# A change to a kernel

A Trainium2 kernel in raw Bass. Each change is traced through the code before it is run; then its result is given, and at the end why.

## The inputs

From the reference program:

~~~python
D_MODEL = 1024
BATCH = 1
SEQ = 256
DEPTH = 1
DEC_BATCH = 8
DEC_SEQ = 1
PAST_LEN = 1024
PAGE_SIZE = 128
N_META = 16
H_A = 4
DK_A = 128
DV_A = 128
CONV_W = 4
CHUNK = 64
H_F = 8
HD_F = 64
Q_BLOCK = 128
N_EXP = 32
TOP_K = 4
D_EXP = D_MODEL
SWIGLU_LIMIT = 7.0
SWIGLU_ALPHA = 1.702
MOE_BLOCK = 128
EPS = 1e-6
QK_A = H_A * DK_A
VW_A = H_A * DV_A
QKV_A = 2 * QK_A + VW_A
W_F = H_F * HD_F
IN_COLS = (QKV_A, VW_A, H_A, H_A, W_F, W_F, W_F, H_F, D_MODEL, D_MODEL)
D_IN = sum(IN_COLS)
kernel_name = 'hybrid_gdn_fox_moe_step'
_drawn_inputs = setup_inputs
def setup_inputs(seed: int = 0) -> dict:
    key = jax.random.key(seed)
    ks = iter(jax.random.split(key, 40))
    def nrm(shape, scale):
        return jax.random.normal(next(ks), shape, jnp.float32) * scale
    L = DEPTH
    n_pages = PAST_LEN // PAGE_SIZE
    n_used = DEC_BATCH * n_pages
    n_pool = n_used + n_used // 4
    page_table = jax.random.permutation(next(ks), n_pool)[:n_used].reshape(DEC_BATCH, n_pages).astype(jnp.int32)
    dt = jnp.exp(jax.random.uniform(next(ks), (L, H_A), jnp.float32, minval=np.log(1e-3), maxval=np.log(1e-1)))
    return dict(
        x_prompt=nrm((BATCH, SEQ, D_MODEL), 1.0),
        x_sample=nrm((DEC_BATCH, DEC_SEQ, D_MODEL), 1.0),
        cache_k=nrm((L, n_pool, PAGE_SIZE, H_F, HD_F), 1.0),
        cache_v=nrm((L, n_pool, PAGE_SIZE, H_F, HD_F), 1.0),
        cache_logf=jax.nn.log_sigmoid(2.0 + nrm((L, n_pool, PAGE_SIZE, H_F), 0.5)),
        state_delta=nrm((L, DEC_BATCH, H_A, DK_A, DV_A), DK_A ** -0.5),
        state_conv=nrm((L, DEC_BATCH, CONV_W - 1, QKV_A), 1.0),
        page_table=page_table,
        meta_tokens=nrm((N_META, D_MODEL), 1.0),
        g_mix=1.0 + nrm((L, D_MODEL), 0.02),
        w_in=nrm((L, D_MODEL, D_IN), D_MODEL ** -0.5),
        conv_w=nrm((L, CONV_W, QKV_A), CONV_W ** -0.5),
        a_log=jnp.log(jax.random.uniform(next(ks), (L, H_A), jnp.float32, minval=1.0, maxval=16.0)),
        dt_bias=dt + jnp.log(-jnp.expm1(-dt)),
        norm_a=1.0 + nrm((L, DV_A), 0.02),
        qn_g=1.0 + nrm((L, HD_F), 0.02),
        kn_g=1.0 + nrm((L, HD_F), 0.02),
        b_forget=2.0 + nrm((L, H_F), 0.5),
        p_a=nrm((L, VW_A, D_MODEL), VW_A ** -0.5),
        p_f=nrm((L, W_F, D_MODEL), W_F ** -0.5),
        w_o=nrm((L, D_MODEL, D_MODEL), D_MODEL ** -0.5),
        g_ffn=1.0 + nrm((L, D_MODEL), 0.02),
        w_router=nrm((L, D_MODEL, N_EXP), D_MODEL ** -0.5),
        b_router=nrm((L, N_EXP), 0.01),
        w_gate=nrm((L, N_EXP, D_MODEL, D_EXP), D_MODEL ** -0.5),
        b_gate=nrm((L, N_EXP, D_EXP), 0.01),
        w_up=nrm((L, N_EXP, D_MODEL, D_EXP), D_MODEL ** -0.5),
        b_up=nrm((L, N_EXP, D_EXP), 0.01),
        w_down=nrm((L, N_EXP, D_EXP, D_MODEL), D_EXP ** -0.5),
        b_down=nrm((L, N_EXP, D_MODEL), 0.01),
    )
def setup_inputs(seed=0):
    import zlib
    import numpy as np
    out = dict(_drawn_inputs(seed))
    spreads = {}
    factors = {'qn_g': 3.331,
     'b_gate': 8.0,
     'b_up': 23.435,
     'b_down': 8.0,
     'norm_a': 2.672,
     'b_router': 3.218}
    for name, (base, spread) in spreads.items():
        noise = np.random.default_rng([zlib.crc32(name.encode()), seed]).standard_normal(out[name].shape)
        drawn = base * np.exp(spread * noise) if base else spread * noise
        out[name] = __import__('jax').numpy.asarray(drawn.astype(out[name].dtype))
    for name, factor in factors.items():
        out[name] = (out[name] * factor).astype(out[name].dtype)
    return out
~~~

## The kernel

This version passes the check below. Parts that the changes do not touch are left out, as marked.

~~~python
import concourse.bass as bass
from concourse import mybir
from contextlib import ExitStack
F32 = mybir.dt.float32
I32 = mybir.dt.int32
U32 = mybir.dt.uint32
ALU = mybir.AluOpType
ACT = mybir.ActivationFunctionType
AX = mybir.AxisListType
P = 128
D = 1024
KT = D // P
NP = 272
NS = 8
NMETA = 16
T = NP + NS
HA = 4
HF = 8
# ... lines 19 to 22 left out
NEXP = 32
# ... lines 24 to 34 left out
NLAST = T - 2 * P
COUNT = [P, P, NLAST]
# ... lines 37 to 48 left out
class Steps:
    def __init__(self, eng, sem, base=0):
        self.eng, self.sem, self.n, self.base = eng, sem, 0, base
    def step(self, ins):
        ins.then_inc(self.sem, 1)
        self.n += 1
        return ins
    def settle(self):
        self.eng.wait_ge(self.sem, self.base + self.n)
    def link(self, ins):
        self.step(ins)
        self.settle()
def spread(ap, axis, n):
    a = ap.unsqueeze(axis)
    return a.to_broadcast([*a.shape[:axis], n, *a.shape[axis + 1:]])
# ... lines 64 to 66 left out
def build(nc, i, o, ctx, stop):
    S = Sems(nc)
# ... lines 69 to 71 left out
    bank = [ctx.enter_context(nc.psum_tensor(f"bank{n}", [P, 512], F32)) for n in range(8)]
    def ps(n, parts, *dims):
        size = 1
        for d in dims:
            size *= d
        a = bank[n][0:parts, 0:size]
        if len(dims) == 2:
            a = a.rearrange("p (a b) -> p a b", a=dims[0])
        if len(dims) == 3:
            a = a.rearrange("p (a b c) -> p a b c", a=dims[0], b=dims[1])
        return a
# ... lines 83 to 89 left out
    ident = sb("ident", [P, P])
    ones = sb("ones", [P, P])
    tri = sb("tri", [P, P])
    tris = sb("tris", [P, P])
# ... lines 94 to 99 left out
    dest = sb("dest", [P, 3, NEXP, 2])
# ... lines 101 to 109 left out
    qk = sb("qk", [P, 8, T], c=mix)
# ... lines 111 to 165 left out
    with nc.Block() as block:
        @block.sync
        def _(sp):
# ... lines 169 to 184 left out
            sp.dma_start(bias16[:, 8:16], i["b_forget"].to_broadcast([P, HF])).then_inc(S["bias_in"], 16)
            sp.dma_start(ea[:, :], i["a_log"].to_broadcast([P, HA])).then_inc(S["alog_in"], 16)
            for half in range(2):
                sp.dma_start(gq[64 * half:64 * half + 64, 0:1], i["qn_g"].rearrange("a d -> d a")).then_inc(S["gq_in"], 16)
                sp.dma_start(gq[64 * half:64 * half + 64, 1:2], i["kn_g"].rearrange("a d -> d a")).then_inc(S["gq_in"], 16)
# ... lines 190 to 217 left out
        def _(pool):
# ... lines 219 to 224 left out
            nc.gpsimd.memset(ones[:, :], 1.0).then_inc(S["consts"], 1)
# ... lines 226 to 241 left out
        def _(act):
# ... lines 243 to 276 left out
            def store(dst, src, kind, name):
                evac_wait(act, kind, name)
                act.dma_start(dst.rearrange("t h d -> t (h d)"), src).then_inc(S["rows_stored"], 16)
# ... lines 280 to 287 left out
            def conv_silu(part):
                act.wait_ge(S["conv_done"], part + 1)
# ... lines 290 to 364 left out
        def _(pe):
# ... lines 366 to 416 left out
            def conv_rows(part):
                evac_wait(pe, "proj", f"A{4 * part + 3}")
# ... lines 419 to 499 left out
        def _(dve):
# ... lines 501 to 511 left out
            for q in range(4):
                dve.wait_ge(S["xT_full"], q + 1)
                k0, c0 = 4 * (q % 2), P * (q // 2)
                tt(hT[:, k0:k0 + 4, c0:c0 + P], ps(q, P, 4, P), spread(gmix[:, k0:k0 + 4], 2, P), ALU.mult).then_inc(S["hT_done"], 1)
            dve.wait_ge(S["xT_full"], 5)
            src = ps(4, P, KT, 64)
            tt(hT[:, :, 2 * P:T], src[:, :, 0:NLAST], spread(gmix[:, :], 2, NLAST), ALU.mult).then_inc(S["hT_done"], 1)
            def squares(src):
                tt(sq[:, :, :], src, src, ALU.mult).then_inc(S["sq_done"], 1)
# ... lines 521 to 531 left out
            def small_columns():
# ... lines 533 to 546 left out
                stt(sm[:, :, 4:8], sm[:, :, 4:8], -1.0, spread(ea[:, :], 1, 4), ALU.mult, ALU.mult).then_inc(S["sm_logs"], 1)
            full_wait(dve, "v", "cw")
            src = ps(bank_of("v", "cw"), P, 12, 28)
            nc.vector.tensor_copy(cwt[:, :, :], src)
            for c in range(12):
                ins = nc.vector.tensor_copy(xs[:, c, :, 0:3], src[:, c, 4:28].rearrange("p (b w) -> p b w", w=3))
            ins.then_inc(S["v_evac"], 1)
            def convolve(part):
                evac_wait(dve, "proj", f"A{4 * part + 3}")
                for w in range(4):
                    for c in range(4 * part, 4 * part + 4):
                        if w == 0:
                            ins = ts(co[:, c, 0:NP], xe[:, c, 0:NP], cwt[:, c, 0:1], None, ALU.mult)
                        else:
                            ins = stt(co[:, c, 0:NP], xe[:, c, w:w + NP], cwt[:, c, w:w + 1], co[:, c, 0:NP], ALU.mult, ALU.add)
                    me.link(ins)
                q = slice(4 * part, 4 * part + 4)
                me.link(tt(xsw[:, q], xs[:, q], spread(cwt[:, q, 0:4], 2, NS), ALU.mult))
                nc.vector.tensor_reduce(co[:, q, NP:T], xsw[:, q], AX.X, ALU.add).then_inc(S["conv_done"], 1)
# ... lines 566 to 579 left out
            squares(qk[:, 0:4])
# ... lines 581 to 583 left out
            for c in range(4):
                normalize(qk[:, c], f"nq{c}", gq[:, 0:1], 8 + c)
            evac_wait(dve, "proj", "k3")
            squares(qk[:, 4:8])
            for c in range(4):
                normalize(qk[:, 4 + c], f"nk{c}", gq[:, 1:2], 12 + c)
# ... lines 590 to 608 left out
    cB = cut(HF * NP).rearrange("p (h n) -> p h n", h=HF)
# ... lines 610 to 619 left out
    U = [sb(f"U{c}", [P, 4, P], c=blk2) for c in range(2)]
# ... lines 621 to 639 left out
    ncT = sb("ncT", [HF, NP], c=blk2)
    mx = sb("mx", [P, 2, 3], c=blk2)
    ls = sb("ls", [P, 2, 3], c=blk2)
    rfx = sb("rfx", [P, HF, NS, NPAGE], c=blk2)
# ... lines 644 to 646 left out
    vT = sb("vT", [P, 4, NS], c=blk2)
    s32 = sb("s32", [P, 6, 4, NS], c=blk2)
# ... lines 649 to 654 left out
    pn, mall, lrec, snb, m1 = (m64[:, n] for n in range(5))
# ... lines 656 to 666 left out
    stage4 = [a[:, 0:256].rearrange("p (n h b) -> p n h b", n=NPAGE, h=HF) for a in stage]
    vsum = [a[:, :, :].rearrange("p a b -> p (a b)") for a in (Tm[1], U[0])]
    ident4 = xorf[:, 0:32]
    cM = [a[:, 256:512].rearrange("p (a b) -> p a b", a=2) for a in stage]
    cM16 = [xorf[0:16, 64 + 16 * a:80 + 16 * a] for a in range(2)]
    SB, PC, OB, VB = 6, 2, 3, 6
    with nc.Block() as block:
# ... lines 674 to 678 left out
        def fcopy(act, h):
            act.wait_ge(S["fT_full"], h + 1)
            t_, bk = pT[h % 2], bank[PC]
            nc.scalar.activation(t_[:, 0:416], bk[:, 0:416], ACT.Copy)
            nc.scalar.activation(t_[0:16, 416:432], bk[0:16, 416:432], ACT.Copy).then_inc(S["fcopy"], 1)
# ... lines 684 to 690 left out
        def _(sp):
# ... lines 692 to 698 left out
            sp.dma_start(cB, c_dram.rearrange("(o h) n -> o h n", o=1).to_broadcast([P, HF, NP])).then_inc(S["cB_in"], 16)
            with sp.Fori(1, NS // 2) as b2:
# ... lines 701 to 713 left out
        def _(pool):
            for c in range(3):
                n = CHUNKS[c][1]
                nc.gpsimd.tensor_copy(U[c][0:n], spread(ident[0:n, 0:n], 1, 4)).then_inc(S["U_set"], 1)
                nc.gpsimd.tensor_copy(Tm[c][0:n], spread(ident[0:n, 0:n], 1, 4)).then_inc(S["U_set"], 1)
            for c in range(3):
# ... lines 720 to 722 left out
                nc.gpsimd.tensor_tensor(Kr[c][0:n], Kr[c][0:n], spread(kd[0:n, c], 2, P), ALU.mult).then_inc(S["Kr_Vb"], 1)
                nc.gpsimd.tensor_tensor(Vb[c][0:n], Vb[c][0:n], spread(sm[0:n, c, 0:4], 2, P), ALU.mult).then_inc(S["Kr_Vb"], 1)
# ... lines 725 to 732 left out
            def biased_mask(h):
                if h >= 2:
                    pool.wait_ge(S["biased"], h - 1)
                nc.gpsimd.tensor_tensor(cM[h % 2], cB[:, h, 0:256].rearrange("p (a b) -> p a b", a=2), spread(nmask[:, :], 1, 2), ALU.add)
                nc.gpsimd.tensor_tensor(cM16[h % 2], cB[0:16, h, 256:NP], nmask[0:16, 0:16], ALU.add).then_inc(S["cM"], 1)
            pool.wait_ge(S["cB_in"], 16)
            pool.wait_ge(S["stage_zero"], 1)
            for h in range(HF):
# ... lines 741 to 749 left out
        def _(act):
# ... lines 751 to 754 left out
            def rows(c):
# ... lines 756 to 760 left out
            for c, (c0, n) in enumerate(CHUNKS):
# ... lines 762 to 767 left out
                if c == 0:
                    rows(0)
# ... lines 770 to 776 left out
                if c == 0:
                    rows(1)
                    rows(2)
            act.wait_ge(S["states"], 1)
            nc.scalar.activation(Xs[:, :], bank[3][:, 64:128], Copy).then_inc(S["Xs"], 1)
            for lv in range(7):
                for c, (c0, n) in enumerate(CHUNKS):
# ... lines 784 to 786 left out
            for c, (c0, n) in enumerate(CHUNKS):
# ... lines 788 to 793 left out
            nc.scalar.activation(pn, pn, Exp).then_inc(S["s_exp"], 1)
# ... lines 795 to 800 left out
            def values_sum(half):
                act.wait_ge(S["vslot3_used"], 2 * half + 2)
                nc.scalar.activation(vsum[half], ps(VB, P, 512), Copy).then_inc(S["vsum"], 1)
            for h in range(HF + 2):
# ... lines 805 to 808 left out
                if h >= HF:
# ... lines 810 to 827 left out
        def _(pe):
            mm, tr = nc.tensor.matmul, nc.tensor.transpose
            def rows(c):
# ... lines 831 to 834 left out
                for h in range(HA):
                    tr(bank[b][0:n, P * h:P * h + P], co[:, 4 + h, c0:c0 + n], ident[:, :])
                    last = tr(bank[b + 1][0:n, P * h:P * h + P], co[:, 8 + h, c0:c0 + n], ident[:, :])
                last.then_inc(S["rows_full"], 1)
            def states(b0, b1):
                for b in range(b0, b1):
                    for h in range(HA):
                        rhs = co[:, 0:8, NP + b].rearrange("p (e h) -> p h e", e=2)[:, h]
# ... lines 843 to 845 left out
            for c, (c0, n) in enumerate(CHUNKS):
                b0 = 4 * (c % 2)
                if c == 1:
                    for r in range(3):
                        rows(r)
# ... lines 851 to 862 left out
            b7 = bank[7][0:HF, P:P + NP]
            pe.wait_ge(S["prep_used"], 2)
            for s, (s0, n) in enumerate(CHUNKS):
                for t in range(s + 1):
                    m = CHUNKS[t][1]
                    last = mm(b7[:, s0:s0 + n], lf[t], (tri if t == s else ones)[0:m, 0:n], start=t == 0, stop=t == s)
# ... lines 869 to 873 left out
            for lv in range(7):
                for c, (c0, n) in enumerate(CHUNKS):
# ... lines 876 to 884 left out
                for c, (c0, n) in enumerate(CHUNKS):
# ... lines 886 to 893 left out
            def scores(h, qt):
# ... lines 895 to 899 left out
                last = mm(dst, qk[hp:hp + 64, j, q0:q0 + nq], qk[hp:hp + 64, 4 + j, 0:nk], start=True, stop=True)
                if qt == 2:
                    last.then_inc(S["fs_full"], 1)
            def delta_rows(v):
# ... lines 904 to 906 left out
                for b in range(4):
                    last = mm(ps(7, P, 4, P)[:, b], s32[:, 3, h, 4 * q + b:4 * q + b + 1].to_broadcast([P, P]), ident[:, :],
                              start=True, stop=True)
                last.then_inc(S["deltas"], 1)
            def values(b):
                pe.wait_ge(S["staged"], b + 1)
                if b == 4:
                    pe.wait_ge(S["vsum"], 1)
                for n in range(NPAGE):
                    slot = 2 * (b % 2) + n // 4
                    if n % 4 == 0:
                        if (b, slot) == (7, 2):
                            pe.wait_ge(S["vslot2_last"], 64)
                        else:
                            pe.wait_ge(S[f"vslot{slot}_in"], (b // 2 + 1) * 64)
                    a = n % 4
                    last = mm(bank[VB][32 * a:32 * a + 32, :], stage[b % 2][:, 32 * n:32 * n + 32], kc[:, slot, n % 4],
# ... lines 924 to 929 stand in the diff
                    pe.wait_ge(S["orr"], c)
                mm(ps(7, P, T), ones[:, :], sq2, start=True, stop=True).then_inc(S["osum"], 1)
            for c in range(3):
                pe.wait_ge(S[f"U{c}"], levels(c))
            pe.wait_ge(S["ex_lf"], 1)
            flat = "p h b n -> p (h b n)"
            b0 = ps(SB, P, 512)
            mm(b0, lows, lfc[:, :, :, :].rearrange(flat), start=True, stop=False)
            mm(b0, ones[:, :], rfx[:, :, :, :].rearrange(flat), start=False, stop=False)
            mm(b0.rearrange("p (x n) -> p x n", n=NPAGE), ones[0:NS, :],
               spread(ex8[:, 0:8, :].rearrange("p h b -> p (h b)"), 2, NPAGE), start=False, stop=True).then_inc(S["sbias_full"], 1)
            mm(bank[7][:, 0:192], ones[0:NS, :], ex8[:, :, :].rearrange("p x b -> p (x b)"), start=True, stop=True
               ).then_inc(S["sbc_full"], 1)
            for c, (c0, n) in enumerate(CHUNKS):
# ... lines 944 to 966 left out
                if c == 0:
                    pe.wait_ge(S["m1"], 1)
                    tr(bank[6][0:64, 0:P], m1, ident[:, :]).then_inc(S["m1T"], 1)
                    pe.wait_ge(S["bge"], 1)
                    for v in range(4):
                        last = tr(bank[7][:, NLAST * v:NLAST * v + NLAST], vr[0:NLAST, 2, P * v:P * v + P],
                                  ident[0:NLAST, 0:NLAST])
                    last.then_inc(S["vT_full"], 1)
                elif c == 1:
                    pe.wait_ge(S["mdiag"], 1)
                    mm(bank[6][:, 0:64], ones[0:64, :], mdiag, start=True, stop=True).then_inc(S["mB"], 1)
            pe.wait_ge(S["vT"], 1)
            mm(bank[7][:, 0:32], ones[:, :], s32[:, 0].rearrange("p h b -> p (h b)"), start=True, stop=True).then_inc(S["qk_sums"], 1)
            pe.wait_ge(S["oT"], 3)
            pe.wait_ge(S["scan_S"], 3)
            for h in range(HF + 2):
                g = h - 2
                if g >= 0:
                    p_, t_, bk = pr[g % 2], pT[g % 2], bank[PC]
# ... lines 986 to 988 left out
                    tr(bk[:, 0:128], p_[:, 0:128], ident[:, :])
                    tr(bk[:, 128:256], p_[:, 128:256], ident[:, :])
                    tr(bk[:, 272:400], p_[:, 256:384], ident[:, :])
                    tr(bk[:, 256:272], p_[0:16, 384:512], ident[0:16, 0:16])
                    tr(bk[:, 400:416], p_[0:16, 512:640], ident[0:16, 0:16])
                    tr(bk[0:16, 416:432], p_[0:16, 640:656], ident[0:16, 0:16]).then_inc(S["fT_full"], 1)
                if h < HF:
# ... lines 996 to 1000 left out
                if h == 1:
                    pe.wait_ge(S["lsum"], 1)
                    mm(bank[6][:, 0:64], ones[:, :], lsum, start=True, stop=True).then_inc(S["lB"], 1)
                elif 2 <= h < 6:
                    if h == 2:
                        pe.wait_ge(S["sample_o"], 1)
                    delta_rows(2 * h - 4)
                elif 6 <= h < 8:
                    if h == 6:
# ... lines 1010 to 1015 stand in the diff
                if g >= 0:
                    pe.wait_ge(S["fcopy"], g + 1)
                    j, hp = g // 2, 64 * (g % 2)
                    if j:
                        pe.wait_ge(S["fout"], j)
                    ob = bank[OB]
                    hs = slice(64 * g, 64 * g + 64)
                    mm(ob[hp:hp + 64, 0:NP], vr[:, 0, hs], t_[:, 0:NP], start=True, stop=False)
                    mm(ob[hp:hp + 64, P:NP], vr[:, 1, hs], t_[:, 272:416], start=False, stop=False)
                    last = mm(ob[hp:hp + 64, 256:NP], vr[0:16, 2, hs], t_[0:16, 416:432], start=False, stop=True)
                    if g % 2:
                        last.then_inc(S["fo_full"], 1)
# ... lines 1028 to 1038 stand in the diff
            tt, ts, stt, cp = nc.vector.tensor_tensor, nc.vector.tensor_scalar, nc.vector.scalar_tensor_tensor, nc.vector.tensor_copy
            red = nc.vector.tensor_reduce
            me.step(tt(lows, ones[:, :], tri[:, :], ALU.subtract))
            me.step(ts(nmask[:, :], tris[:, :], -1e30, None, ALU.mult))
            me.link(tt(iota_i[:, :], iota_i[:, :], part_i[:, :], ALU.bitwise_xor))
            me.step(cp(xorf, iota_i[:, :]))
            me.step(nc.vector.memset(mx[:, :, :], 0.0))
            me.link(nc.vector.memset(ls[:, :, :], 1.0))
            for c, (c0, n) in enumerate(CHUNKS):
# ... lines 1048 to 1050 left out
                me.link(cp(Gc[0:n, c], G))
                r_, d_ = raw[0:n, :, 0:n], dec[0:n, :, 0:n]
                dve.wait_ge(S["EGB"], c + 1)
                me.link(tt(r_, GB[0:n], spread(Gc[0:n, c], 2, n), ALU.subtract))
# ... lines 1055 to 1060 left out
                me.link(tt(d_, d_, spread(lows[0:n, 0:n], 1, 4), ALU.mult))
                tt(Am[c][0:n], d_, spread(sm[0:n, c, 0:4], 2, n), ALU.mult).then_inc(S[f"A{c}_set"], 1)
                dve.wait_ge(S["decT"], c + 1)
                me.link(tt(r_, r_, QK, ALU.mult))
                tt(PT[c][0:n, :, 0:n], r_, spread(tri[0:n, 0:n], 1, 4), ALU.mult).then_inc(S["prep_used"], 1)
                tt(co[:, 0:4, c0:c0 + n], co[:, 0:4, c0:c0 + n], EGB[:, :, 0:n], ALU.mult).then_inc(S["qg_done"], 1)
                me.link(stt(nbe[0:n, c], nbe[0:n, c], -1.0, sm[0:n, c, 0:4], ALU.mult, ALU.mult))
            def off_blocks(c, n, lv):
                stt(Em[c][0:n], spread(xorf[0:n, 0:n], 1, 4), float(2 << lv), Am[c][0:n], ALU.is_lt, ALU.mult
                    ).then_inc(S[f"E{c}"], 1)
            for c, (c0, n) in enumerate(CHUNKS):
# ... lines 1072 to 1074 left out
            ts(ncT[:, :], bank[7][0:HF, P:P + NP], -1.0, None, ALU.mult).then_inc(S["ncT"], 1)
            for lv in range(7):
                for c, (c0, n) in enumerate(CHUNKS):
# ... lines 1078 to 1081 left out
                for c, (c0, n) in enumerate(CHUNKS):
# ... lines 1083 to 1091 left out
            me.link(red(dD[:, 0, 0:8], prod8.rearrange("p (h d) -> p h d", h=HF), AX.X, ALU.add))
            i8 = ident[0:NS, 0:NS]
            tt(ex8[:, 8:16, :], spread(dD[:, 0, 0:8], 2, NS), spread(i8, 1, 8), ALU.mult)
            tt(ex8[:, 16:20, :], spread(sm[0:NS, 3, 0:4], 2, NS), spread(i8, 1, 4), ALU.mult)
            dve.wait_ge(S["egr"], 1)
            tt(ex8[:, 20:24, :], spread(egr[:, :], 2, NS), spread(i8, 1, 4), ALU.mult)
            tt(ex8[:, 0:8, :], spread(sm[0:NS, 3, 8:16], 2, NS), spread(i8, 1, 8), ALU.mult).then_inc(S["ex_lf"], 1)
            def rest(c, n):
                if c == 0:
                    cp(Rm[0:n], Vb[c][0:n]).then_inc(S["Rm"], 1)
# ... lines 1102 to 1106 left out
            def new_state(c):
                dve.wait_ge(S["SU_full"], c + 1)
                if c == 0:
                    cp(St[:, :, :], ps(3, P, 4, P)).then_inc(S["scan_S"], 1)
# ... lines 1111 to 1118 left out
            tt(s32[:, 0], co[:, 0:4, NP:T], co[:, 4:8, NP:T], ALU.mult).then_inc(S["qkprod"], 1)
# ... lines 1120 to 1124 left out
            me.step(cp(snb, bank[7][:, 64:128]))
            cp(bge[:, :, :].rearrange("p x b -> p (x b)"), bank[7][:, 128:192]).then_inc(S["bge"], 1)
# ... lines 1127 to 1129 left out
            ts(mdiag, ident[0:64, 0:64], mcol, None, ALU.mult).then_inc(S["mdiag"], 1)
            dve.wait_ge(S["vT_full"], 1)
            cp(vT[:, :, :], ps(7, P, 4, NLAST)[:, :, 16:NLAST]).then_inc(S["vT"], 1)
# ... lines 1133 to 1136 left out
            tt(scr, scr, spread(mall, 2, NPAGE), ALU.subtract)
            tt(pn, snb, mall, ALU.subtract).then_inc(S["s_arg"], 1)
            new_state(2)
            for a in stage:
                me.step(nc.vector.memset(a[:, 0:256], 0.0))
            me.link(tt(ident4, ident[:, 0:32], ident[:, 32:64], ALU.add))
            me.link(tt(ident4, ident4, ident[:, 64:96], ALU.add))
            tt(ident4, ident4, ident[:, 96:P], ALU.add).then_inc(S["stage_zero"], 1)
            def put_stage(b):
                if b >= 2:
                    dve.wait_ge(S[f"vslot{2 * (b % 2) + 1}_used"], b // 2)
                    me.step(nc.vector.memset(stage4[b % 2][:, :, :, (b - 2) % 4], 0.0))
                cp(stage4[b % 2][:, :, :, b % 4], sc[:, :, b].rearrange("p h n -> p n h")).then_inc(S["staged"], 1)
            X = Xs[:, :].rearrange("p (b h e) -> p e h b", h=4, e=2)
            beta, eg = bge[:, 0:4], bge[:, 4:8]
            def sample_outputs():
                dve.wait_ge(S["Xs"], 1)
                dve.wait_ge(S["qk_sums"], 1)
                me.link(tt(s32[:, 1], X[:, 1], eg, ALU.mult))
                me.link(tt(s32[:, 1], co[:, 8:12, NP:T], s32[:, 1], ALU.subtract))
                me.step(tt(s32[:, 3], s32[:, 1], beta, ALU.mult))
                me.link(tt(s32[:, 4], X[:, 0], eg, ALU.mult))
                me.link(tt(s32[:, 2], bank[7][:, 0:32].rearrange("p (h b) -> p h b", h=4), s32[:, 3], ALU.mult))
                me.step(tt(co[:, 8:12, NP:T], s32[:, 4], s32[:, 2], ALU.add))
                dve.wait_ge(S["lB"], 1)
                me.link(tt(lrec, bank[6][:, 0:64], pn, ALU.add))
                nc.vector.reciprocal(lrec, lrec).then_inc(S["sample_o"], 1)
            def state_update(v):
# ... lines 1165 to 1167 left out
                for n in range(4 * q, 4 * q + 4):
                    s_ = sS[:, 4 * n + h]
                    last = stt(s_, ps(7, P, 4, P)[:, n % 4], co[:, 4 + h, NP + n:NP + n + 1], s_, ALU.mult, ALU.add)
# ... lines 1171 to 1178 left out
            for h in range(HF + 2):
                g = h - 1
                if 0 <= g < HF:
# ... lines 1182 to 1187 left out
                if h < HF:
# ... lines 1189 to 1192 left out
                    me.step(tt(p_[:, 0:128], bank[bx][:, 0:128], k_[:, 0], ALU.add))
                    me.step(tt(p_[:, 128:256], bank[bx][:, 128:256], cB[:, h, 0:128], ALU.add))
                    me.step(tt(p_[:, 256:384], bank[bx][:, 256:384], k_[:, 1], ALU.add))
                    me.step(tt(p_[0:16, 384:640], bank[by][0:16, 0:256], cB[0:16, h, 0:256], ALU.add))
                    tt(p_[0:16, 640:656], bank[by][0:16, 256:272], cM16[h % 2], ALU.add).then_inc(S["biased"], 1)
                    me.settle()
# ... lines 1199 to 1219 left out
                    put_stage(h - 1)
                if h >= 3 and h % 2:
                    j = (h - 2) // 2
                    dve.wait_ge(S["fo_full"], j + 1)
                    cp(qk[:, j, 0:NP], ps(OB, P, NP)).then_inc(S["fout"], 1)
                if 6 <= h < 8:
# ... lines 1226 to 1241 stand in the diff
        return
    S.renew()
    COLS = [(0, P), (P, P), (2 * P, NLAST)]
    blk3 = ctx.enter_context(ExitStack())
    wgx = nc.alloc_sbuf_tensor_at("wgx", [P, KT, D], F32, offset=163808)
    wux = nc.alloc_sbuf_tensor_at("wux", [P, KT, D], F32, offset=196576)
# ... lines 1248 to 1252 left out
    wr = sb("wr", [P, KT, NEXP], c=blk3)
    brt = sb("brt", [P, NEXP], c=blk3)
    ss3 = sb("ss3", [P, 4], c=blk3)
    mask = sb("mask", [P, 3, NEXP], c=blk3)
    rid_i = sb("rid_i", [P, 3], I32, c=blk3)
    valid = sb("valid", [P, 1], c=blk3)
    lg = sb("lg", [P, 3, NEXP], c=blk3)
# ... lines 1260 to 1262 left out
    oh4 = sb("oh4", [P, 3, TOPK, NEXP], c=blk3)
    wsum = sb("wsum", [P, 3], c=blk3)
    rank = sb("rank", [P, 3, NEXP], c=blk3)
# ... lines 1266 to 1269 left out
    KINDS = ["gate", "up", "down"]
# ... lines 1271 to 1275 left out
    with nc.Block() as block:
        @block.sync
        def _(sp):
# ... lines 1279 to 1282 left out
            sp.dma_start(brt[:, :], i["b_router"].to_broadcast([P, NEXP])).then_inc(S["wr_in"], 16)
# ... lines 1284 to 1301 left out
        def _(act):
            me = Steps(act, S["act3"])
            nc.scalar.preload_act_table_set("natural_log_exp_and_others")
            def store(t):
                act.wait_ge(S["h2_rows"], t + 1)
                act.dma_start(h_dram[P * t:P * t + COUNT[t], :], h2r[0:COUNT[t], t]).then_inc(S["h2_stored"], 16)
            for t in range(3):
                n = COUNT[t]
# ... lines 1310 to 1317 left out
        def _(pe):
            mm, tr = nc.tensor.matmul, nc.tensor.transpose
            for j in range(2 * KT):
# ... lines 1321 to 1324 left out
                w, src = (pa, co[:, 8:12]) if j < KT else (pf, qk[:, 0:4])
                for k in range(4):
                    last = mm(ps(j % 4, P, T), w[:, k, P * (j % KT):P * (j % KT) + P], src[:, k], start=k == 0, stop=k == 3)
                last.then_inc(S["branch_full"], 1)
            def turned(t):
                n = COUNT[t]
# ... lines 1331 to 1333 left out
                for k in range(KT):
                    last = tr(bank[k // 4][:, P * (k % 4):P * (k % 4) + n], h2r[0:n, t, P * k:P * k + P], ident[0:n, 0:n])
                last.then_inc(S["h2T_full"], 1)
            def logits(t):
                c0, n = COLS[t]
                pe.wait_ge(S["h2T"], t + 1)
                for k in range(KT):
                    last = mm(bank[2][0:n, NEXP * t:NEXP * t + NEXP], h2T[:, k, c0:c0 + n], wr[:, k], start=k == 0, stop=k == KT - 1)
# ... lines 1342 to 1344 left out
            for t in range(3):
                if t < 2:
                    for half in range(2):
                        for k in range(KT):
                            last = mm(bank[4 + 2 * t + half][:, :], mixT[:, k, P * t:P * t + P], wd[:, k, 512 * half:512 * half + 512],
# ... lines 1350 to 1355 left out
                                      start=k == 0, stop=k == KT - 1)
                last.then_inc(S["wo_full"], 1)
                if t:
                    turned(t - 1)
            pe.wait_ge(S["wr_in"], 32)
            logits(0)
            logits(1)
# ... lines 1363 to 1373 stand in the diff
            me = Steps(dve, S["dve3"])
            tt, ts, stt, cp = nc.vector.tensor_tensor, nc.vector.tensor_scalar, nc.vector.scalar_tensor_tensor, nc.vector.tensor_copy
            red = nc.vector.tensor_reduce
            for j in range(KT):
                dve.wait_ge(S["branch_full"], j + 1)
                tt(mixT[:, j], ps(j % 4, P, T), sg[:, j], ALU.mult).then_inc(S["mixed"], 1)
            for j in range(KT):
# ... lines 1381 to 1383 left out
            def x_mid(t):
                dve.wait_ge(S["wo_full"], t + 1)
                if t < 2:
                    for half in range(2):
                        c = slice(512 * half, 512 * half + 512)
                        last = tt(xr[:, t, c], xr[:, t, c], bank[4 + 2 * t + half][:, :], ALU.add)
                else:
                    for a in range(4):
                        c = slice(256 * a, 256 * a + 256)
                        last = tt(xr[0:NLAST, 2, c], xr[0:NLAST, 2, c], bank[4][32 * a:32 * a + NLAST, 0:256], ALU.add)
                last.then_inc(S["x_mid"], 1)
            def rows(t):
                n = COUNT[t]
                dve.wait_ge(S["rstd_m"], t + 1)
                stt(h2r[0:n, t], xr[0:n, t], ss3[0:n, t:t + 1], gffn[0:n, :], ALU.mult, ALU.mult).then_inc(S["h2_rows"], 1)
            def columns(t):
                c0, n = COLS[t]
                dve.wait_ge(S["h2T_full"], t + 1)
                for q in range(2):
                    last = cp(h2T[:, 4 * q:4 * q + 4, c0:c0 + n], ps(q, P, 4, P)[:, :, 0:n])
                last.then_inc(S["h2T"], 1)
            x_mid(0)
            dve.wait_ge(S["gffn_in"], 16)
            rows(0)
            x_mid(1)
            columns(0)
            rows(1)
            x_mid(2)
            columns(1)
            rows(2)
            columns(2)
            me.link(nc.vector.memset(valid[:, :], 0.0))
            me.step(nc.vector.memset(valid[0:NLAST, :], 1.0))
            me.step(nc.vector.memset(lg[:, :, :], 0.0))
            me.link(nc.vector.memset(m8[:, :, :], 0.0))
            dve.wait_ge(S["iota3"], 2)
            me.step(cp(iota64[:, :], iota_i[:, 0:SLOTS]))
            me.step(cp(dest[:, :, :, 0], spread(rid_i[:, :], 2, NEXP)))
            dve.wait_ge(S["logits"], 1)
            dve.wait_ge(S["wr_in"], 32)
            for t in range(3):
                n = COUNT[t]
                me.step(tt(lg[0:n, t], bank[2][0:n, NEXP * t:NEXP * t + NEXP], brt[0:n, :], ALU.add))
            me.settle()
            for t in range(3):
                me.step(nc.vector.max(out=m8[:, t], in_=lg[:, t]))
            me.settle()
            for t in range(3):
                me.step(nc.vector.max_index(ix8[:, t], m8[:, t], lg[:, t]))
            tt(w4[:, :, :], m8[:, :, 0:TOPK], m8[:, :, 0:1].to_broadcast([P, 3, TOPK]), ALU.subtract).then_inc(S["w4_arg"], 1)
            me.settle()
            me.link(cp(idf[:, :, :], ix8[:, :, 0:TOPK]))
            me.link(ts(idf[:, 2], idf[:, 2], valid[:, :], None, ALU.mult))
            for t in range(3):
                me.step(tt(oh4[:, t], spread(iota64[:, 0:NEXP], 1, TOPK), spread(idf[:, t], 2, NEXP), ALU.is_equal))
            me.settle()
            me.link(red(mask[:, :, :], oh4[:, :, :, :].rearrange("p t k e -> p t e k"), AX.X, ALU.add))
            ts(mask[:, 2], mask[:, 2], valid[:, :], None, ALU.mult).then_inc(S["mask"], 1)
# ... lines 1442 to 1444 left out
            me.step(tt(w4[:, :, :], w4[:, :, :], spread(wsum[:, :], 2, TOPK), ALU.mult))
            me.settle()
            for t in range(3):
                me.step(tt(oh4[:, t], oh4[:, t], spread(w4[:, t], 2, NEXP), ALU.mult))
            me.settle()
            me.link(red(lg[:, :, :], oh4[:, :, :, :].rearrange("p t k e -> p t e k"), AX.X, ALU.add))
            me.link(tt(dest[:, :, :, 1], lg[:, :, :], mask[:, :, :], ALU.mult))
            dve.wait_ge(S["ranks"], 1)
            me.step(cp(rank[:, :, :], ps(3, P, 3, NEXP)))
            me.link(red(cnt[:, 0:1], bank[3][:, 96:128], AX.X, ALU.max))
            me.step(ts(cnt[:, 1:2], cnt[:, 0:1], float(SLOTS - 1), None, ALU.add))
            me.link(stt(code[:, :, :], rank[:, :, :], 1.0, mask[:, :, :], ALU.add, ALU.mult))
            me.step(ts(code[:, :, :], code[:, :, :], -1.0, None, ALU.add))
            me.link(cp(cnt_i[:, :], cnt[:, 1:2]))
# ... lines 1459 to 1471 left out
    xT = sb("xT", [P, 4, P], c=blk4)
    sig = sb("sig", [P, 512], c=blk4)
    bgu = sb("bgu", [2 * NEXP, D], c=blk4)
    pick = sb("pick", [2 * NEXP, NEXP], c=blk4)
    sel = sb("sel", [2 * NEXP, SLOTS], c=blk4)
    hi64 = sb("hi64", [P, 1], c=blk4)
    bdn = sb("bdn", [NEXP, D], c=blk4)
    weT = sb("weT", [NEXP, T], c=blk4)
# ... lines 1480 to 1486 left out
    def turns(eng):
        return rounds(eng) * 5 + 2
    with nc.Block() as block:
        @block.sync
        def _(sp):
            for n, name in enumerate(("gate", "up")):
                sp.dma_start(bgu[NEXP * n:NEXP * n + NEXP, :], i["b_" + name][0]).then_inc(S["bgu_in"], 16)
            sp.dma_start(bdn[:, :], i["b_down"][0]).then_inc(S["bdn_in"], 16)
            load_half(sp, 3, 1, 1)
            def refill(j, e, kind, turn):
                sp.wait_ge(S[f"{kind}0_used"], turn + 1)
                load_half(sp, j, e, 0)
                sp.wait_ge(S[f"{kind}_full"], turn + 1)
                load_half(sp, j, e, 1)
            refill(5, 1, "gate", 0)
            with sp.Fori(0, rounds(sp)) as five:
                for j in range(6, 21):
                    refill(j, (five * 5 + j // 3) % NEXP, KINDS[(j - 5) % 3], five * 5 + (j - 5) // 3)
# ... lines 1505 to 1508 left out
            sp.wait_ge(S["rows2"], 1)
# ... lines 1510 to 1513 left out
        def _(pool):
# ... lines 1515 to 1523 left out
            n = turns(pool)
            with pool.Fori(0, n) as turn:
                pool.wait_ge(S["xgT_full"], turn + 1)
                gather(turn + 1)
            pool.wait_ge(S["xg_in"], n * 16)
        @block.tensor
        def _(pe):
            mm, tr = nc.tensor.matmul, nc.tensor.transpose
            def lists(k, e):
                pe.wait_ge(S["oh"], k + 1)
                pe.wait_ge(S["lcol"], k)
                for t in range(3):
                    n = COUNT[t]
                    last = mm(bank[7][:, 0:2], oh[0:n, t].rearrange("p a s -> p (a s)"), dest[0:n, t, bass.ds(e, 1), :],
                              start=t == 0, stop=t == 2)
                last.then_inc(S["idx_full"], 1)
            def biases(turn):
                pe.wait_ge(S["sel"], turn + 1)
                for a in range(2):
                    c = slice(512 * a, 512 * a + 512)
                    mm(bank[0][64 * a:64 * a + 64, :], sel[0:NEXP, :], bgu[0:NEXP, c], start=True, stop=False)
                    mm(bank[1][64 * a:64 * a + 64, :], sel[NEXP:2 * NEXP, :], bgu[NEXP:2 * NEXP, c], start=True, stop=False)
            def product(name, b, x, j, before):
                for k in range(KT):
                    if k % 4 == 0:
                        pe.wait_ge(S[f"slot{j % 5}{k // 4}_in"], (before + (j // 5 + 1)) * 16)
                    for a in range(2):
                        last = mm(bank[b][64 * a:64 * a + 64, :], x[:, k % 4, 64 * (k // 4):64 * (k // 4) + 64],
                                  slots[j % 5][:, k, 512 * a:512 * a + 512], start=name == "down" and k == 0, stop=k == KT - 1)
                    if k == 3:
                        last.then_inc(S[f"{name}0_used"], 1)
                last.then_inc(S[f"{name}_full"], 1)
            def combine(t, banks):
                for a in range(2):
                    q = slice(64 * a, 64 * a + 64)
                    last = mm(bank[banks[a]][0:COUNT[t], :], comb[q, P * t:P * t + COUNT[t]], ysb[q, :], start=True, stop=True)
                return last
            def down_biases(t, banks):
                for a in range(2):
                    last = mm(bank[banks[a]][0:COUNT[t], :], weT[:, P * t:P * t + COUNT[t]], bdn[:, 512 * a:512 * a + 512],
                              start=True, stop=True)
                return last
            def first_rows():
                pe.wait_ge(S["oh"], 1)
                for t in range(3):
                    n = COUNT[t]
                    for a in range(2):
                        last = mm(bank[2][64 * a:64 * a + 64, :], oh[0:n, t, a], h2r[0:n, t, 512 * a:512 * a + 512],
# ... lines 1572 to 1582 stand in the diff
                else:
                    pe.wait_ge(S["xg_in"], turn * 16)
# ... lines 1585 to 1604 stand in the diff
                pe.wait_ge(S["added1"], turn + 1)
                pe.sem_inc(S["added1_seen"], 1)
                rows(2, (4, 5)).then_inc(S["comb2"], 1)
                pe.wait_ge(S["h_act"], turn + 1)
                for t in range(4):
                    last = tr(bank[2][:, P * t:P * t + P], u1[:, :].rearrange("p (c t) -> p t c", t=4)[:, t], ident[:, :])
                last.then_inc(S["hT_full"], 1)
                biases(turn + 1)
                pe.wait_ge(S["hT2"], turn + 1)
                product("down", 3, hT2, j + 2, before)
            n = turns(pe)
            expert(0, 0, 0, down_biases)
            expert(1, 3, 0)
            with pe.Fori(0, rounds(pe)) as five:
# ... lines 1619 to 1624 left out
            for t in range(3):
                combine(t, LATE[t]).then_inc(S[f"last{t}"], 1)
        @block.scalar
        def _(act):
# ... lines 1629 to 1631 left out
            with act.Fori(0, turns(act)) as turn:
                act.wait_ge(S["gate_evac"], turn + 1)
                nc.scalar.activation(sig[:, :], g1[:, :], ACT.Sigmoid, scale=1.702).then_inc(S["sig"], 1)
                act.wait_ge(S["hT_full"], turn + 1)
                nc.scalar.activation(hT2[:, :, :], ps(2, P, 4, P), ACT.Copy).then_inc(S["hT2"], 1)
                act.wait_ge(S["comb2"], turn + 1)
                act.wait_ge(S["down_full"], turn + 1)
                nc.scalar.activation(ysb[:, :], ps(3, P, 512), ACT.Copy).then_inc(S["down_evac"], 1)
        @block.vector
        def _(dve):
            tt, ts, stt, cp = nc.vector.tensor_tensor, nc.vector.tensor_scalar, nc.vector.scalar_tensor_tensor, nc.vector.tensor_copy
            def onehot(k, e):
                dve.wait_ge(S["idx_full"], k)
                c_ = code[:, :, bass.ds(e, 1)]
                for a in range(2):
                    last = tt(oh[:, :, a], spread(iota64[:, :], 1, 3), c_.to_broadcast([P, 3, SLOTS]), ALU.is_equal)
                last.then_inc(S["oh"], 1)
                dve.wait_ge(S["oh"], k + 1)
                ts(c_, c_, -float(SLOTS), None, ALU.add).then_inc(S["code"], 1)
            def tokens(k):
                dve.wait_ge(S["idx_full"], k + 1)
                tt(idx[:, :], bank[7][:, 0:1], hi64[:, :], ALU.add).then_inc(S["idx"], 1)
            def columns():
                cp(lcol[:, :], bank[7][:, 0:2]).then_inc(S["lcol"], 1)
            def add(t, banks):
                n = COUNT[t]
                for a in range(2):
                    c = slice(512 * a, 512 * a + 512)
                    last = tt(xr[0:n, t, c], xr[0:n, t, c], bank[banks[a]][0:n, :], ALU.add)
                return last
            def selector(k, e):
                cp(sel[:, :], pick[:, bass.ds(e, 1)].to_broadcast([2 * NEXP, SLOTS])).then_inc(S["sel"], 1)
            onehot(0, 0)
            nc.vector.memset(hi64[0:64, :], float(NOROW)).then_inc(S["hi64"], 1)
# ... lines 1666 to 1685 stand in the diff
                dve.wait_ge(S["gate_full"], turn + 1)
                ts(g1[:, :], ps(0, P, 512), 7.0, None, ALU.min).then_inc(S["gate_evac"], 1)
                selector(turn + 1, (turn + 1) % NEXP)
                dve.wait_ge(S["sig"], turn + 1)
                tt(g1[:, :], g1[:, :], sig[:, :], ALU.mult).then_inc(S["gs"], 1)
                dve.wait_ge(S["comb1"], turn + 1)
                add(1, (4, 5)).then_inc(S["added1"], 1)
                dve.wait_ge(S["up_full"], turn + 1)
                ts(u1[:, :], ps(1, P, 512), -7.0, 7.0, ALU.max, ALU.min).then_inc(S["up_evac"], 1)
                dve.wait_ge(S["up_evac"], turn + 1)
                dve.wait_ge(S["gs"], turn + 1)
                stt(u1[:, :], u1[:, :], 1.0, g1[:, :], ALU.add, ALU.mult).then_inc(S["h_act"], 1)
                dve.wait_ge(S["comb2"], turn + 1)
                add(2, (4, 5)).then_inc(S["added2"], 1)
                dve.wait_ge(S["lcol"], turn + 1)
                ts(comb[:, :], rowf[:, :], lcol[:, 0:1], lcol[:, 1:2], ALU.is_equal, ALU.mult).then_inc(S["comb_set"], 1)
# ... lines 1702 to 1707 stand in the diff
_INS = ["x_prompt", "x_sample", "cache_k", "cache_v", "cache_logf", "state_delta", "state_conv", "page_table",
        "meta_tokens", "g_mix", "w_in", "conv_w", "a_log", "dt_bias", "norm_a", "qn_g", "kn_g", "b_forget",
        "p_a", "p_f", "w_o", "g_ffn", "w_router", "b_router", "w_gate", "b_gate", "w_up", "b_up", "w_down", "b_down"]
_OUTS = {
    "y_prompt": (1, 256, 1024), "y_sample": (8, 1, 1024),
    "k_prompt": (1, 1, 272, 8, 64), "v_prompt": (1, 1, 272, 8, 64), "logf_prompt": (1, 1, 272, 8),
# ... lines 1714 to 1717 left out
def kernel(**inputs):
# ... lines 1719 to 1723 left out
    for name in _INS:
        a = np.ascontiguousarray(inputs[name])
        arrays[f"in_{name}"] = a
        ins[name] = nc.dram_tensor(f"in_{name}", a.shape, mybir.dt.from_np(a.dtype), kind="ExternalInput").ap()
# ... lines 1728 to 1732 left out
~~~

## The check

Each version is built for the chip and then run in the instruction-level simulator with its race detector on. The run must end, and the outputs must be finite and agree with the reference within bounds. A version can fail by a data race, a semaphore race, a deadlock, NaN or inf, wrong values, a read of memory that it has not written, or a refusal by the build. The simulator fills memory that was never written with NaN and refuses most reads of bytes that still belong to an earlier tile.

## Change 1, to the kernel above

~~~diff
--- before.py
+++ after.py
@@ -924,6 +924,11 @@
                               start=b % 4 == 0 and n < 4, stop=b % 4 == 3 and n >= 4)
                     if n % 4 == 3:
                         last.then_inc(S[f"vslot{slot}_used"], 1)
+            def picked(half):
+                for c in range(4):
+                    x = 16 * c + 8 * half
+                    last = mm(bank[4][:, x:x + 8], vsum[half][:, P * c:P * c + P], ident4[:, 8 * c:8 * c + 8], start=True, stop=True)
+                return last
             def output_sums(c):
                 pe.wait_ge(S["osq"], c + 1)
                 if c:
@@ -1010,6 +1015,8 @@
                         pe.wait_ge(S["sS_done"], 8)
                     output_sums(2 * h - 12)
                 if g >= 0:
+                    if g == HF - 1:
+                        picked(0)
                     values(g)
                 if 2 <= h < 6:
                     delta_rows(2 * h - 3)
@@ -1028,11 +1035,7 @@
                 if 6 <= h < 8:
                     output_sums(2 * h - 11)
             pe.wait_ge(S["vsum"], 2)
-            for c in range(4):
-                for half in range(2):
-                    x = 16 * c + 8 * half
-                    last = mm(bank[4][:, x:x + 8], vsum[half][:, P * c:P * c + P], ident4[:, 8 * c:8 * c + 8], start=True, stop=True)
-            last.then_inc(S["picked"], 1)
+            picked(1).then_inc(S["picked"], 1)
         @block.vector
         def _(dve):
             me = Steps(dve, S["dve2"])
@@ -1226,16 +1229,21 @@
                     output_gate(2 * h - 11)
                     if h == 6:
                         output_square(2)
+            def part(a, e):
+                return a[64 * e:64 * e + 64].rearrange("p (c e b) -> p e c b", c=4, e=2)[:, e]
+            rows2 = [slice(0, 64), slice(64, P)]
+            for e, hs in enumerate(rows2):
+                me.step(tt(s32[hs, 5], part(pn, e), vT[hs], ALU.mult))
             dve.wait_ge(S["picked"], 1)
-            for e in range(2):
-                hs = slice(64 * e, 64 * e + 64)
-                def heads(a):
-                    return a[hs].rearrange("p (c e b) -> p e c b", c=4, e=2)[:, e]
-                t_ = s32[hs, 5]
-                me.link(tt(t_, heads(pn), vT[hs], ALU.mult))
+            me.settle()
+            for e, hs in enumerate(rows2):
+                t_ = s32[hs, 5].rearrange("p c (g b) -> p c g b", g=2)
                 src = bank[4][hs, 0:64].rearrange("p (c g e b) -> p e c g b", c=4, g=2, e=2)[:, e]
-                me.link(tt(t_.rearrange("p c (g b) -> p c g b", g=2), t_.rearrange("p c (g b) -> p c g b", g=2), src, ALU.add))
-                me.link(tt(qk[hs, 0:4, NP:T], t_, heads(lrec), ALU.mult))
+                me.step(tt(t_, t_, src, ALU.add))
+            me.settle()
+            for e, hs in enumerate(rows2):
+                me.step(tt(qk[hs, 0:4, NP:T], s32[hs, 5], part(lrec, e), ALU.mult))
+            me.settle()
     blk2.close()
     attn.close()
     if stop < 3:
@@ -1363,11 +1371,12 @@
             turned(2)
             logits(2).then_inc(S["logits"], 1)
             pe.wait_ge(S["mask"], 1)
-            for t in range(3):
-                for u in range(t + 1):
-                    last = mm(bank[3][:, NEXP * t:NEXP * t + NEXP], (tris if u == t else ones)[:, :], mask[:, u], start=u == 0, stop=u == t)
-            for u in range(3):
-                last = mm(bank[3][:, 96:128], ones[:, :], mask[:, u], start=u == 0, stop=u == 2)
+            ranks = bank[3][:, 0:P].rearrange("p (t e) -> p t e", t=4)
+            mm(ranks[:, 0], tris[:, :], mask[:, 0], start=True, stop=True)
+            mm(ranks[:, 1:4], ones[:, :], spread(mask[:, 0], 1, 3), start=True, stop=False)
+            mm(ranks[:, 1:3], tris[:, :], mask[:, 1:3], start=False, stop=False)
+            mm(ranks[:, 2:4], ones[:, :], spread(mask[:, 1], 1, 2), start=False, stop=False)
+            last = mm(ranks[:, 3], ones[:, :], mask[:, 2], start=False, stop=True)
             last.then_inc(S["ranks"], 1)
         @block.vector
         def _(dve):
@@ -1572,11 +1581,15 @@
                                   start=t == 0, stop=t == 2)
                 last.then_inc(S["first_rows"], 1)
             first_rows()
-            lists(0, 0)
-            for t in range(3):
-                n = COUNT[t]
-                last = tr(bank[3][0:NEXP, P * t:P * t + n], dest[0:n, t, :, 1], ident[0:n, 0:n])
-            last.then_inc(S["weT_full"], 1)
+            pe.wait_ge(S["bgu_in"], 32)
+            biases(0)
+            def expert_weights():
+                for t in range(3):
+                    n = COUNT[t]
+                    last = tr(bank[3][0:NEXP, P * t:P * t + n], dest[0:n, t, :, 1], ident[0:n, 0:n])
+                last.then_inc(S["weT_full"], 1)
+                pe.wait_ge(S["weT"], 1)
+                pe.wait_ge(S["bdn_in"], 16)
             def expert(turn, j, before, rows=combine):
                 if rows is down_biases:
                     pe.wait_ge(S["first_in"], 1)
@@ -1585,20 +1598,22 @@
                 for t in range(4):
                     last = tr(bank[6][:, P * t:P * t + P], xg[:, :].rearrange("p (c t) -> p t c", t=4)[:, t], ident[:, :])
                 last.then_inc(S["xgT_full"], 1)
-                lists(turn + 1, (turn + 1) % NEXP)
                 if rows is down_biases:
-                    pe.wait_ge(S["weT"], 1)
-                    pe.wait_ge(S["bdn_in"], 16)
+                    lists(0, 0)
+                    pe.wait_ge(S["xT"], 1)
+                    product("gate", 0, xT, j, before)
+                    lists(1, 1)
+                    expert_weights()
+                else:
+                    lists(turn + 1, (turn + 1) % NEXP)
                 if rows is combine:
                     pe.wait_ge(S["down_evac"], turn)
                     pe.wait_ge(S["comb_set"], turn)
                     pe.wait_ge(S["added2"], turn)
                 rows(0, (4, 5)).then_inc(S["comb0"], 1)
-                if rows is down_biases:
-                    pe.wait_ge(S["bgu_in"], 32)
-                    biases(0)
-                pe.wait_ge(S["xT"], turn + 1)
-                product("gate", 0, xT, j, before)
+                if rows is combine:
+                    pe.wait_ge(S["xT"], turn + 1)
+                    product("gate", 0, xT, j, before)
                 pe.wait_ge(S["added0"], turn + 1)
                 rows(1, (4, 5)).then_inc(S["comb1"], 1)
                 product("up", 1, xT, j + 1, before)
@@ -1666,20 +1681,23 @@
             nc.vector.memset(hi64[64:P, :], float(NOROW + 1)).then_inc(S["hi64"], 1)
             for n in range(2):
                 cp(pick[NEXP * n:NEXP * n + NEXP, :], ident[NEXP * n:NEXP * n + NEXP, NEXP * n:NEXP * n + NEXP]).then_inc(S["pick"], 1)
-            dve.wait_ge(S["hi64"], 2)
-            tokens(0)
-            columns()
             dve.wait_ge(S["pick"], 2)
             selector(0, 0)
             dve.wait_ge(S["rowi"], 1)
             cp(rowf[:, :], rowi).then_inc(S["rowf"], 1)
+            dve.wait_ge(S["hi64"], 2)
+            dve.wait_ge(S["xgT_full"], 1)
+            cp(xT[:, :, :], ps(6, P, 4, P)).then_inc(S["xT"], 1)
+            tokens(0)
+            columns()
+            onehot(1, 1)
             dve.wait_ge(S["weT_full"], 1)
             cp(weT[:, :], bank[3][0:NEXP, 0:T]).then_inc(S["weT"], 1)
-            onehot(1, 1)
             dve.wait_ge(S["rowf"], 1)
-            with dve.Fori(0, turns(dve)) as turn:
-                dve.wait_ge(S["xgT_full"], turn + 1)
-                cp(xT[:, :, :], ps(6, P, 4, P)).then_inc(S["xT"], 1)
+            def one_turn(turn, first=False):
+                if not first:
+                    dve.wait_ge(S["xgT_full"], turn + 1)
+                    cp(xT[:, :, :], ps(6, P, 4, P)).then_inc(S["xT"], 1)
                 tokens(turn + 1)
                 dve.wait_ge(S["comb0"], turn + 1)
                 add(0, (4, 5)).then_inc(S["added0"], 1)
@@ -1702,6 +1720,9 @@
                 dve.wait_ge(S["comb_set"], turn + 1)
                 columns()
                 onehot(turn + 2, (turn + 2) % NEXP)
+            one_turn(0, True)
+            with dve.Fori(1, turns(dve)) as turn:
+                one_turn(turn)
             for t in range(3):
                 dve.wait_ge(S[f"last{t}"], 1)
                 add(t, LATE[t]).then_inc(S[f"rows{t}"], 1)
~~~

### Trace

1. The hunks in order.
 - PE block 2, definition: `picked(half)` writes bank 4, columns 16c+8·half, from `vsum[half]` and `ident4`.
 - PE block 2, loop: `picked(0)` is issued at g = 7, before `values(7)`. `picked(1)` after the loop carries `S["picked"]`.
 - DVE block 2 tail: the product into `s32[hs, 5]` moves ahead of the `picked` wait, and links become steps with settles.
 - PE block 3: the ranks in bank 3, columns 0:128, now take five wide matmuls.
 - PE block 4: `biases(0)` moves before expert 0, and `lists(0, 0)`, gate 0, `lists(1, 1)` and the weT transposes are reordered inside it.
 - DVE block 4: turn 0 is peeled out of the Fori. The first `xT` copy, `tokens(0)`, `columns()` and `onehot(1, 1)` are reordered.

2. Is `vsum[0]` complete when `picked(0)` reads it? `values(4)` holds `pe.wait_ge(S["vsum"], 1)`, and PE passes it at h = 6. ACT writes `vsum[0]` with the first increment. `picked(0)` comes at h = 9. `ident4` is finished before `stage_zero`, and `staged` follows on DVE; `values` waits for `staged`. The second half keeps `wait_ge(S["vsum"], 2)`. Both reads are ordered.

3. Can bank 4 still be in use at h = 9? Named users in this loop are bank 2 (PC), 3 (OB), 6 (VB) and 7. The score banks `bx`, `by` are chosen in omitted lines. If bank 4 is one of them, its last content is scores for h = 7 at the latest, read by the `p_` additions. At g = 7 PE already transposes `p_` for head 7, which is made from those additions, and `fcopy` comes later still. `values(7)` accumulates in bank 6. A start flag in bank 4 clears only bits of bank 4, and each 8-column group is one closed matmul, so the data from `picked(0)` survives `picked(1)`. For c = 3 the columns are 48:56 and 56:64, the same as before.

4. DVE tail. Is `vT` visible for the early product? Its copy increments `S["vT"]`, PE waits on that before `qk_sums`, and `sample_outputs` waits on `qk_sums`. `pn` is already read in `sample_outputs` after `lB`. The printed code uses `s32` planes 0 to 4 elsewhere and plane 5 only here. Shapes: `part(pn, e)` is [64, 4, 8], `vT[hs]` [64, 4, 8], `s32[hs, 5]` [64, 4, 8].

5. Both products touch disjoint partitions. `me.settle()` precedes the addition, another settle precedes the product with `lrec`, and a third ends the block. `t_` becomes [64, 4, 2, 4] and `src` is also [64, c 4, g 2, b 4]. `lrec` reaches DVE through `sample_o`, which PE waits for at h = 2, long before `picked`. SBUF inputs of each operation share a start partition. The chain of read-after-write is closed.

6. Ranks by hand. The first matmul puts tris·m0 into group 0. The second, with start, puts ones·m0 in groups 1, 2, 3; the Trainium skill's PSUM page says such a start clears the bits of the whole bank but not the data, so group 0 stays and is never added to. Third: group 1 += tris·m1 and group 2 += tris·m2. Fourth: groups 2 and 3 += ones·m1. Fifth: group 3 += ones·m2.
 Results: g1 = m0+tris m1; g2 = m0+m1+tris m2; g3 = total. These equal the removed loops, and the counts are small integers, exact in fp32.

7. Does it matter that groups 1 and 2 never see a stop? The PSUM page states that the last flag has no observable effect. DVE reads only after `ranks`, attached to the last matmul, and matmuls complete in order. `spread(mask[:, 0], 1, 3)` is [128, 3, 32] against an output [128, 3, 32]; a repeated moving operand names only read bytes.

8. Block 4 start. PE: `first_rows` (oh ≥ 1), wait `bgu_in` 32 (two DMAs, full total), `biases(0)` waits sel ≥ 1. Could sel depend on PE? DVE does `onehot(0, 0)` with idx_full ≥ 0, the memsets, pick, `selector(0, 0)`. None needs PE. Banks 0 and 1 receive biases; between that and gate 0, PE writes banks 6 and 7 only, so the set bits and values remain. `product("gate", ...)` has start False and adds onto them.

9. Turn 0 order. PE: first_in, transposes to bank 6, xgT_full = 1, lists(0): oh ≥ 1, lcol ≥ 0, idx_full = 1, then wait xT ≥ 1. DVE: rowi, rowf, hi64, xgT_full ≥ 1, xT = 1, tokens(0) with idx_full ≥ 1, lcol = 1, onehot(1) giving oh = 2, then weT_full. PE: gate 0, lists(1) with oh ≥ 2 and lcol ≥ 1, idx_full = 2, transposes to bank 3, weT_full, wait weT. DVE copies weT, then tokens(1) with idx_full ≥ 2, then comb0. PE gives comb0, waits added0 ≥ 1. DVE adds and finds gate_full already at 1. No cycle appears.

10. Does DVE overwrite `oh` while PE reads it? `onehot(1)` waits idx_full ≥ 1, later in PE order than `first_rows` and `lists(0)`. Bank 7: lists(1) waits lcol 1, and `columns()` follows the `tokens(0)` read on the strict FIFO of DVE. `idx` written twice: the wait on oh 2 inside `onehot(1)` lies between. The Pool gather for turn 1 starts after xgT_full 1; its `idx` wait is in omitted lines, and the values of `idx` are one per tokens call in the same order as before.

11. `sel` for turn 1 is written after gate_full ≥ 1, past `biases(0)` in PE order. `weT` goes through bank 3 before down product 0, which PE issues after the weT wait. Whether `rowi` overlaps `xT` cannot be read in the printed lines, but its copy still precedes the xT write.

12. Peeled loop, trips 1, middle and last. Turn 1: DVE xgT_full ≥ 2, xT = 2; PE `lists(2, 2)` wants oh ≥ 3 and lcol ≥ 2, both given at the end of `one_turn(0)`; then xT ≥ 2. Turn 5: xT wait 6, sixth increment. Last turn n−1: xT = n, since one copy precedes and the Fori(1, n) adds n−1. The `xT` rewrite at turn 1 follows the up product of turn 0, because xgT_full 2 comes after it on PE.

13. No fault was found. The riskiest new access is PE's early gate product for turn 0 with `xT`, closed by `pe.wait_ge(S["xT"], 1)`; next is bank 4 at h = 9, ordered by the head-7 chain. The forecast is a pass, with the remainder on omitted score banks and the `rowi` location.

Verdict before the run: it passes the check (chance of passing: 85 in 100).

### Result

The version passed the check. It also gave the right result on a Trainium2 chip.

## Why change 1 passed

A near version deadlocked:

~~~text
DeadlockException: Deadlock detected!
simulate(): machine quiescent with 6 timeline(s) still parked — deadlock:
  The program has branches, so an instruction said to be still to come may never run.
  Core 0: DVE is stuck at I-5747 (TensorCopy, kernel.py:1721): xgT_full (Sem145) is 32 and must be >= 33. Everything found on this core that adds to it has run; PE I-5493 (Matmult, kernel.py:1599) is the last in program order.
  Core 0: SP is stuck at I-4750 (DMACopy, kernel.py:1515): rows0 (Sem140) is 0 and must be >= 1. DVE I-5756 (TensorTensor, kernel.py:1675) would add 1, but comes 4 instructions after I-5747, where DVE is stuck.
[cut]
~~~

From that version to this one:

~~~diff
--- before.py
+++ after.py
@@ -1695,5 +1695,8 @@
             cp(weT[:, :], bank[3][0:NEXP, 0:T]).then_inc(S["weT"], 1)
             dve.wait_ge(S["rowf"], 1)
-            with dve.Fori(0, turns(dve)) as turn:
+            def one_turn(turn, first=False):
+                if not first:
+                    dve.wait_ge(S["xgT_full"], turn + 1)
+                    cp(xT[:, :, :], ps(6, P, 4, P)).then_inc(S["xT"], 1)
                 tokens(turn + 1)
                 dve.wait_ge(S["comb0"], turn + 1)
@@ -1718,6 +1721,7 @@
                 columns()
                 onehot(turn + 2, (turn + 2) % NEXP)
-                dve.wait_ge(S["xgT_full"], turn + 2)
-                cp(xT[:, :, :], ps(6, P, 4, P)).then_inc(S["xT"], 1)
+            one_turn(0, True)
+            with dve.Fori(1, turns(dve)) as turn:
+                one_turn(turn)
             for t in range(3):
                 dve.wait_ge(S[f"last{t}"], 1)
~~~

The fragile place is the peeled `xT` copy on DVE. PE raises `xgT_full` once per `expert` call, and the message stops at 32 with no adder left, so there are 32 turns: `rounds * 5 + 2` with 6 rounds.

The near version took the first copy before the loop. It then ended each trip with `dve.wait_ge(S["xgT_full"], turn + 2)` and another copy. Its last trip, turn 31, therefore asked for 33. The message shows DVE at that copy, with `xgT_full` "is 32 and must be >= 33". SP was parked on `rows0`, whose increment comes 4 instructions after the point where DVE is stuck.

Here the copy heads each trip under `if not first:`. `one_turn(0, True)` skips it, and `with dve.Fori(1, turns(dve)) as turn:` waits for 2 to 32. With the copy before turn 0 that makes 32 copies for 32 increments. The deciding rule, that a wait cannot ask for more than the program's increments supply, comes from the code's counts and the message.

The new turn-0 order also closes: PE gives `xgT_full` 1 and `lists(0, 0)` before waiting on `xT` 1, and DVE needs only those from PE before it supplies `xT`, `lcol` 1 and `oh` 2.

The trace in hindsight. The forecast was right. Step 12 decided it: one copy before the loop and "the Fori(1, n) adds n−1" make n, which recounts as 1 + 31 = 32, the value at which the message shows `xgT_full` stopping. Step 9 correctly closed the turn-0 order, and steps 6 and 7 the rank sums. Steps 3, 10 and 11 left doubts on omitted lines: the banks `bx` and `by`, the Pool wait on `idx`, and the place of `rowi`. The simulator's pass shows that none produced a reported race or wrong value there, and the chip run gave the right result.

To carry over. When the first trip of a loop is peeled and a wait-and-copy moves with it, count the waits of the peeled part plus every trip against the producer's total increments, and check the target of the last trip as well as the first.
